# Two-layer backbone with convolution, recurrent and attention mixers and routed experts

A Trainium2 kernel in Tile, and a series of changes to it. Each change is traced through the code, then its result is given.

The kernel runs two layers over 256 latent and 256 context tokens, each with a mixer, a normalisation, a router and a set of 16 experts, and the second layer computes experts for the latent tokens only. Most weights arrive by DMA through `Feeder`, which splits them into high and low parts so that TensorE can multiply them in `F32R`. In `moe_latent` the experts other than 0 and 1 are ordered by load: four places hold 128 slots, the other twelve hold 64 slots and stack high and low parts on the 128 partitions, which the `fold` matmul later adds. Tokens beyond an expert's capacity go through `overflow`, a conditional block that reads `XN` and writes `YD` in DRAM. The framework derives the semaphores from tile accesses, and `in_order` adds edges that keep the traced order of each engine in `ENGINES` inside the expert loop.

## The inputs

The reference program's inputs, by name, type and shape:

~~~text
x: float32 [1, 256, 1024]
c: float32 [1, 1024]
ctx: float32 [1, 256, 1024]
c_ctx: float32 [1024]
ada_w: float32 [2, 1024, 6144]
ada_b: float32 [2, 6144]
norm_mix_g: float32 [2, 1024]
norm_ffn_g: float32 [2, 1024]
w_out: float32 [2, 1024, 1024]
ab_w_in: float32 [1, 1024, 2048]
a_dw_w: float32 [1, 31, 512]
a_dw_b: float32 [1, 512]
a_ln_g: float32 [1, 512]
a_ln_b: float32 [1, 512]
b_conv_w: float32 [1, 4, 512]
b_conv_b: float32 [1, 512]
b_gate_w: float32 [1, 2, 2, 4, 128, 128]
b_gate_b: float32 [1, 2, 2, 512]
b_lambda: float32 [1, 2, 512]
cd_w_in: float32 [1, 1024, 3072]
c_conv_w: float32 [1, 3, 512]
d_rpb: float32 [1, 8, 15, 31]
router_w: float32 [1024, 16]
router_bias: float32 [16]
moe_w_gate: float32 [2, 16, 1024, 512]
moe_w_up: float32 [2, 16, 1024, 512]
moe_w_down: float32 [2, 16, 512, 1024]
final_g: float32 [1024]
~~~

## The kernel

This version passes the check below. Parts that the changes do not touch are left out, as marked.

~~~python
from collections import deque
from contextlib import ExitStack, contextmanager
import concourse.bass as bass
from concourse import mybir
F32 = mybir.dt.float32
F32R = mybir.dt.float32r
BF = mybir.dt.bfloat16
I32 = mybir.dt.int32
AF = mybir.ActivationFunctionType
OP = mybir.AluOpType
AX = mybir.AxisListType
D = 1024
SEQ = 256
CTX = 256
NE = 16
FF = 512
EPS = 1e-6
NH = 8
HD = 64
NTMP = 5
RAWA, NHL = 3, 8
RAWB0, RAWB1, RAWC0 = 7, 4, 1
RAWM0, RAWM1 = 1, 0
BOOST = 300
POOL_CONV = (3,)
POOL_ACT, NCM = 1, 2
ADA_IN_0 = 2
FIRST = 7
XADD = lambda r, nh, i: "G"
HADD = lambda last, nh, i, n: not last or nh and i % 2 and i < n - 1
DIAG = lambda n: n % 2
ADA_E1 = 0
ROUTE_STEPS = {4: {3: "C0", 5: "L0 C1", 7: "L1 C2"}, 2: {3: "C0"}}
ROUTE_ORDER = {4: "X00 C3 L2 L3 X01", 2: "L0 C1 X00 L1"}
PMADD = "GGG"
PVADD = "VVV"
GBOOST = 0
XSTEPS = {4: ("10", "11", ""), 2: ("01", "", "")}
PRE_ADA = 4
LAG_E = 2
POOL_TAPS = 0
PE_TAPS = 16
LN_A, LN_B, LN_C = 0, 2, 2
RP_POS = 1
HOLD = 4
ADA_PRE = 3
ADA_V, ADA_G, ADA_E, ADA_1 = 1, 1, 2, 1
LAG = 2
BIG = (0, 1, 4, 9)
PL_A, PL_B, PL_C = (), (), ()
PL_S = 0
# ... lines 52 to 55 left out
ENGINES = [getattr(mybir.EngineType, e) for e in ("PE", "Activation", "DVE", "Pool")]
MARKS = []
class Feeder:
    def __init__(self, tc, pool):
# ... lines 60 to 65 left out
        self.ada, self.na, self.ns, self.pool_lo = None, 0, 0, 0
    def add(self, src, inner, columns=False):
        self.todo.append((src, inner, columns))
    def slots(self):
        return RAWA + sum(x[1] for x in (self.extra, self.extra2) if x)
    def raw_tile(self, stream=False):
        self.n += 1
        turn = self.n % self.slots()
        if stream and self.extra2 and not self.only and turn >= self.slots() - self.extra2[1]:
            return self.extra2[0].tile([128, 2048], F32, name="rawy", tag="rawy", bufs=self.extra2[1])
        if stream and self.extra and (turn < self.extra[1] or self.only):
            return self.extra[0].tile([128, 2048], F32, name="rawx", tag="rawx", bufs=self.extra[1])
        return self.pool.tile([128, 2048], F32, name="raw", tag="raw", bufs=RAWA)
    def ada_tile(self):
        self.na += 1
        if not self.ada or self.na % (2 * self.ada[1]) >= self.ada[1]:
            return self.raw_tile(True)
        return self.ada[0].tile([128, 2048], F32, name="rawm", tag="rawm", bufs=self.ada[1])
# ... lines 84 to 100 left out
    def pair(self):
        self.np += 1
        if self.hl and self.np % (NHL // 2 + self.hl[1]) < self.hl[1]:
            return [self.hl[0].tile([128, 1024], F32R, name="hlx", tag="hlx", bufs=2 * self.hl[1]) for _ in range(2)]
        return [self.pool.tile([128, 1024], F32R, name="hl", tag="hl", bufs=NHL) for _ in range(2)]
# ... lines 106 to 129 left out
    def split(self):
        while len(self.ready) < self.ahead and (self.part or self.loaded or self.todo):
            self.one()
            self.one()
    def get(self):
        self.split()
        return self.ready.popleft()
def backbone_kernel(tc, x, c, ctx, c_ctx, ada_w, ada_b, norm_mix_g, norm_ffn_g, w_out,
# ... lines 138 to 141 left out
    with ExitStack() as es:
        pool = es.enter_context(tc.tile_pool(name="persist", bufs=1))
        psum = es.enter_context(tc.tile_pool(name="psum", bufs=1, space=bass.MemoryType.PSUM))
        dram = es.enter_context(tc.tile_pool(name="dram", bufs=1, space=bass.MemoryType.DRAM))
        _body(tc, nc, pool, psum, dram, locals())
def _body(tc, nc, pool, psum, dram, a):
    dbg = a["dbg"] or {}
    V, S, G, T, Q = nc.vector, nc.scalar, nc.gpsimd, nc.tensor, nc.sync
    MARKS.clear()
    def mark(label, ins):
        MARKS.append((label, ins.ins.name))
    def dump(name, ap):
        if name in dbg:
            Q.dma_start(dbg[name], ap.bitcast(F32) if ap.dtype == F32R else ap)
    def dump_h(name):
        if name in dbg:
            Q.dma_start(dbg[name], H)
    def open_pool(name, side=None):
        cm = tc.tile_pool(name=name, bufs=1, reuse_waits="tile", **({"side": side} if side else {}))
        return cm, cm.__enter__()
    def close_pool(cm):
        cm.__exit__(None, None, None)
    XENG = {"V": V, "G": G}
    @contextmanager
    def in_order():
        cur = nc.cur_bb
        traced = cur.bb.instructions
        first = len(traced)
        yield
        assert nc.cur_bb is cur
        prev = {}
        for i in traced[first:]:
            if i.engine in ENGINES:
                if i.engine in prev:
                    tc.add_manual_dep(i, prev[i.engine].name, mybir.DependencyInfo(
                        mybir.DependencyClass.NoSync, mybir.DependencyReason.DATA), reason="in_order")
                prev[i.engine] = i
    feed = Feeder(tc, pool)
    turns = [0, True]
    def bank(hold=False):
        turns[0] ^= 1
        side = "psb" if hold or turns[1] and turns[0] else "psa"
        return psum.tile([128, 512], F32, name=side, tag=side, bufs=4)
    def tmp(n=512, dt=F32):
        return pool.tile([128, 512], dt, name="tmp", tag="tmp", bufs=NTMP)[:, :n]
    ident = pool.tile([128, 128], F32, name="ident")
    G.memset(ident, 0.0)
    G.affine_select(out=ident, in_=ident, pattern=[[-1, 128]], base=0, channel_multiplier=1,
                    compare_op=OP.not_equal, fill=1.0)
    CR = tmp()
    Q.dma_start(CR[0:8, :128], a["c"].rearrange("o (k p) -> (o k) p", p=128))
    Q.dma_start(CR[8:16, :128], a["c_ctx"].rearrange("(k p) -> k p", p=128))
    H = pool.tile([128, 4, D], F32, name="H")
    def load_h():
        for r, nm in enumerate(("x", "ctx")):
            Q.dma_start(H[:, 2 * r:2 * r + 2], a[nm][0].rearrange("(t p) d -> p t d", p=128))
    def Hh(i, nh):
        return H[:, i, 512 * nh:512 * nh + 512]
    def Hi(i):
        return H[:, i]
    PRa, PRb = tmp(), tmp()
    prow = {}
    def rows_of(dst, items):
        n = 0
        for name, ap in items:
            Q.dma_start(dst[n:n + ap.shape[0], :128], ap)
            prow[name] = n
            n += ap.shape[0]
    def tr(ap, o=1):
        return ap.rearrange("(k p) -> k p", p=128) if o == 1 else ap
    rows_of(PRa, (("gmix", a["norm_mix_g"].rearrange("l (k p) -> (l k) p", p=128)),
                  ("ada_b0", a["ada_b"][0, 0:2048].rearrange("(k p) -> k p", p=128)),
                  ("ada_b1", a["ada_b"][1, 0:2048].rearrange("(k p) -> k p", p=128))))
    load_h()
    V.memset(PRb[:, :128], 0.0)
    def late_params():
        rows_of(PRb, (("a_dw_b", a["a_dw_b"].rearrange("o (k p) -> (o k) p", p=128)),
                      ("a_ln_g", a["a_ln_g"].rearrange("o (k p) -> (o k) p", p=128)),
                      ("a_ln_b", a["a_ln_b"].rearrange("o (k p) -> (o k) p", p=128)),
                      ("b_conv_w", a["b_conv_w"].rearrange("o t (k p) -> (o t k) p", p=128)),
                      ("b_conv_b", a["b_conv_b"].rearrange("o (k p) -> (o k) p", p=128)),
                      ("b_gate_b", a["b_gate_b"].rearrange("o d g (k p) -> (o d g k) p", p=128)),
                      ("b_lam", a["b_lambda"].rearrange("o d (k p) -> (o d k) p", p=128))))
        for nm in ("a_dw_b", "a_ln_g", "a_ln_b", "b_conv_w", "b_conv_b", "b_gate_b", "b_lam"):
            prow[nm] += 48
        Q.dma_start(PRb[:124, 128:256], a["a_dw_w"].rearrange("o t (k p) -> (o t k) p", p=128))
        Q.dma_start(PRb[:12, 256:384], a["c_conv_w"].rearrange("o t (k p) -> (o t k) p", p=128))
        for l in range(2):
            row_params(l)
        Q.dma_start(RW, a["router_w"].rearrange("(k p) e -> p k e", p=128))
        Q.dma_start(RB, a["router_bias"].unsqueeze(0).broadcast_to([128, NE]))
    RW = pool.tile([128, 8, NE], F32, name="RW")
    RB = pool.tile([128, NE], F32, name="RB")
    RM_ = pool.tile([128, 2, 8, NE], F32, name="RWm")
    CB = pool.tile([128, 2, NE], F32, name="CB")
    def router_prep(layer):
        A = Am[layer]
        sh2 = pool.tile([128, 8, 2], F32, name="sh2", tag="sh2", bufs=1)
        for t in range(2):
            pt = bank()
            for kk in range(4):
                T.transpose(pt[:, 128 * kk:128 * kk + 128], A[:, t, 128 * kk:128 * kk + 128], ident)
            v = pt.rearrange("p (kk j r) -> p kk j r", kk=4, j=4)
            for j in range(2):
# ... lines 246 to 254 left out
        cb2 = pool.tile([128, NE], F32, name="cb2", tag="cb2", bufs=1)
        V.tensor_copy(cb2[:2], pc[:2, 64:64 + NE])
        for r in range(2):
            T.matmul(pc[:, NE * r:NE * r + NE], ident[:2, r:r + 1].broadcast_to([2, 128]), cb2[:2], start=True, stop=True)
        V.tensor_copy(CB, pc[:, :2 * NE].rearrange("p (r e) -> p r e", r=2))
    onesm = pool.tile([128, 128], F32, name="onesm")
    G.memset(onesm, 1.0 / 512.0)
    half = pool.tile([128, 1], F32, name="half")
    G.memset(half, -0.5)
    gsum = pool.tile([128, 32], F32, name="gsum")
    V.tensor_tensor(gsum, ident[:, 0:32], ident[:, 32:64], OP.add)
    V.tensor_tensor(gsum, gsum, ident[:, 64:96], OP.add)
    V.tensor_tensor(gsum, gsum, ident[:, 96:128], OP.add)
    def ada_unit(layer, t, i):
        s = feed.ada_tile()
# ... lines 270 to 277 left out
    Am = [pool.tile([128, 2, 512], F32, name=f"Am{l}") for l in range(2)]
    def row_params(layer):
        src = a["ada_b"][layer].rearrange("(t j n) -> j t n", t=3, j=4)
        for r in range(2):
            Q.dma_start(Am[layer][r::32], src[:, 1:3])
    V.memset(Am[0], 0.0)
    V.memset(Am[1], 0.0)
    condT = pool.tile([128, 8, 32], F32, name="condT")
# ... lines 286 to 290 left out
    def ada_mm(pa, s, k):
        for j in range(4):
            r = T.matmul(pa[32 * j:32 * j + 32], condT[:, k], s[:, 512 * j:512 * j + 512], start=k == 0, stop=k == 7)
        return r
    class Ada:
        def __init__(self, layer, t):
            self.layer, self.t, self.k, self.pa, self.q, self.fin = layer, t, 0, None, deque(), None
        def load(self, n=1):
            for _ in range(n):
                k = self.k + len(self.q)
                if k < 8:
                    self.q.append(ada_unit(self.layer, self.t, k))
# ... lines 303 to 322 left out
        def finish(self):
# ... lines 324 to 326 left out
            if t == 2:
                GF = tmp()
# ... lines 329 to 333 left out
    ss = pool.tile([128, 8], F32, name="ss")
    rs = pool.tile([128, 4], F32, name="rs")
# ... lines 336 to 343 left out
    PRT = pool.tile([128, 128], F32, name="PRT")
    DWT = pool.tile([128, 136], F32, name="DWT")
    def param(name, i=0):
        return PRT[:, prow[name] + i:prow[name] + i + 1]
    SCs = [pool.tile([128, 8, 2], F32, name=f"SC{l}") for l in range(2)]
    SHs = [pool.tile([128, 8, 2], F32, name=f"SH{l}") for l in range(2)]
# ... lines 350 to 371 left out
    def xhl(nT, k):
        o = 1024 * (k % 2)
        return nT[k // 2][:, o:o + 512], nT[k // 2][:, o + 512:o + 1024]
    def proj_k(pt, nT, wp, k):
        whi, wlo = (w.rearrange("p (k f) -> p k f", f=128) for w in wp)
        xh, xl = xhl(nT, k)
        for m, (l, r) in enumerate(((whi[:, k], xh), (whi[:, k], xl), (wlo[:, k], xh))):
            ins = T.matmul(pt, l, r, start=k == 0 and m == 0, stop=k == 7 and m == 2)
        return ins
    def proj(nT, wp):
        pt = bank()
        for k in range(8):
            ins = proj_k(pt, nT, wp, k)
        mark("proj", ins)
        return pt
    def norm_T(layer, pl, ada=None, each=None):
# ... lines 388 to 391 left out
        SC, SH = SCs[layer], SHs[layer]
        nT = [pl.tile([128, 2048], F32R, name="nT", tag="nT", bufs=4) for _ in range(4)]
# ... lines 394 to 415 left out
    def split_to(dst_hi, dst_lo, src, eng=G):
        S.activation(dst_hi, src, AF.Copy)
        eng.tensor_tensor(dst_lo, src, dst_hi.bitcast(F32), OP.subtract)
# ... lines 419 to 425 left out
    def vg_unit(g):
        feed.add(tuple(abw[:, :, 512 * b + 128 * g:512 * b + 128 * g + 128] for b in range(2)), 256, True)
    def half_unit(b):
        for h in range(2):
            feed.add(abw[:, :, 512 * b + 256 * h:512 * b + 256 * h + 256], 256, True)
    ada00 = Ada(0, 0)
    vg_unit(3)
    def load_ada(n):
        feed.extra, feed.only = (P0, FIRST), True
        ada00.load(n)
        feed.extra, feed.only = None, False
# ... lines 437 to 451 left out
        def __init__(self, n):
            self.n, self.wps, self.pts = n, None, None
        def __call__(self, nT, k):
            if self.wps is None:
                self.wps = [feed.get() for _ in range(self.n)]
                self.pts = [bank() for _ in range(self.n)]
            for wp, pt in zip(self.wps, self.pts):
                proj_k(pt, nT, wp, k)
# ... lines 460 to 470 left out
    SP8 = pool.tile([128, 8], F32, name="SP8")
    NSP8 = pool.tile([128, 8], F32, name="NSP8")
    w8 = pool.tile([128, 4, 8], F32, name="w8")
# ... lines 474 to 491 left out
    def ada_fill(n):
        for _ in range(n):
            if pend:
                pend[0].step()
                if pend[0].k == 8:
                    pend.popleft()
    def seg(ap):
        return ap.rearrange("p (s t) -> p s t", s=2)
    ups = PW.tile([128, 2304], F32, name="ups", tag="ups", bufs=1)
# ... lines 501 to 510 left out
    u2 = PW.tile([128, 2048], F32, name="u2", tag="u2", bufs=1)
    def taps(g, eng, ts):
        dst = seg(u2[:, 512 * g:512 * g + 512])
        for t in ts:
# ... lines 515 to 518 left out
            elif eng is G:
                m_ = seg(PR_.tile([128, 512], F32, name="cm", tag="cm", bufs=1))
# ... lines 521 to 526 left out
    def taps_pe(g, ts):
        pt = bank()
        diag = PR_.tile([128, 2048], F32, name="diag", tag="iv", bufs=1)
# ... lines 530 to 538 left out
    vl = PR_.tile([128, 2048], F32, name="vl", tag="vl", bufs=1)
    gws = [None, None]
    def load_gates(d):
        gws[d] = PR_.tile([128, 2, 4, 128], F32, name="gw", tag="gw", bufs=1)
        Q.dma_start(gws[d], a["b_gate_w"][0, d].rearrange("g n k j -> k g n j"))
    ubs = [PR_.tile([128, 2, 260], F32, name="ub")]
# ... lines 545 to 563 left out
    def lru_gates(d):
        rg[d] = PR_.tile([128, 2048], F32, name="rg", tag="rg", bufs=1)
        iv[d] = PR_.tile([128, 2048], F32, name="iv", tag="iv", bufs=1)
        th[d] = PR_.tile([128, 2048], F32, name="th", tag="th", bufs=2)
# ... lines 568 to 595 left out
    def lru(d):
        if d:
            load_gates(1)
        lru_gates(d)
        lru_coeff(d)
        lru_scan(d)
# ... lines 602 to 605 left out
    gg = PR_.tile([128, 2048], F32, name="gg", tag="vl", bufs=1)
# ... lines 607 to 610 left out
    def row_bc(A, third, j0, r, nh):
        pb = bank()
        c0 = 32 * (j0 + nh) + r
        T.matmul(pb, ident[:, c0:c0 + 1].broadcast_to([128, 128]), A[:, third - 1], start=True, stop=True)
        return pb
    def gates(A, gb, ntile):
        nr = (ntile + 1) // 2
        for r in range(nr):
            for nh in range(2):
                S.activation(gb[:, 1024 * r + 512 * nh:1024 * r + 512 * nh + 512], row_bc(A, 1, 0, r, nh), AF.Copy)
# ... lines 621 to 677 left out
    mT = [(PM if i % 2 else PL).tile([128, 2048], F32R, name=f"mT{i}") for i in range(4)]
# ... lines 679 to 684 left out
    gb = PW.tile([128, 2304], F32, name="gb", tag="ups", bufs=1)
# ... lines 686 to 700 left out
    feed.load()
    out1 = out_proj(gb, m_of, 4, 1, False)
    score = pool.tile([128, 4, NE], F32, name="score")
    selt = pool.tile([128, 4, NE], F32, name="selt")
    xts = {}
    def columns(i, junk, last):
        for k4 in range(2):
            pt = bank()
            for k in range(4):
                T.transpose(pt[:, 128 * k:128 * k + 128], Hi(i)[:, 128 * (4 * k4 + k):128 * (4 * k4 + k) + 128], ident)
            (V.tensor_copy if k4 and last else S.copy)(xts[i][:, 512 * k4:512 * k4 + 512], pt)
        rstd(i, junk)
    def logits(i):
        plg = bank()
        for k in range(8):
            T.matmul(plg[:, :NE], xts[i][:, 128 * k:128 * k + 128], RM_[:, i // 2, k], start=k == 0, stop=k == 7)
        V.scalar_tensor_tensor(selt[:, i], plg[:, :NE], rs[:, i:i + 1], CB[:, i // 2], OP.mult, OP.add)
        if i == 0:
            S.activation(score[:, 0, 0:1], selt[:, 0, 0:1], AF.Sigmoid)
    XN = dram.tile([512, D], F32, name="XN")
    xns = {}
    def normed(layer, r, nh):
        A, xn = Am[layer], xns[r]
        psc, psh = row_bc(A, 2, 0, r, nh), row_bc(A, 1, 2, r, nh)
        engs = [XADD(r, nh, i) for i in range(2)]
        if G in [XENG[c] for c in engs]:
            sh = tmp()
            S.activation(sh, psh, AF.Copy)
        for i in range(2):
            t = x_ = xn[:, D * i + 512 * nh:D * i + 512 * nh + 512]
            if layer:
                t = tmp()
                x_ = xn[:, D * i:D * i + D].rearrange("q (k p) -> q p k", k=8)[:, 64 * nh:64 * nh + 64]
            V.scalar_tensor_tensor(t, Hh(2 * r + i, nh), rs[:, 2 * r + i:2 * r + i + 1], psc, OP.mult, OP.mult)
            b_ = sh if engs[i] == "G" else psh
            if layer:
                t, b_ = (w.rearrange("q (p k) -> q p k", k=8) for w in (t, b_))
            XENG[engs[i]].tensor_tensor(x_, t, b_, OP.add)
        if nh and layer == 0:
            for i in range(2):
                Q.dma_start(XN[128 * (2 * r + i):128 * (2 * r + i) + 128], xn[:, D * i:D * i + D])
    def out_route(layer, gb, m_of, ntile, junk, prep=None):
        def do(steps):
# ... lines 744 to 759 left out
    def more(n):
        for _ in range(n):
            next(out1, None)
    more(LN_A)
    pm = bank()
    if PMADD:
        us_ = tmp()
        PMADD_E = {"G": G, "V": V}
# ... lines 768 to 785 left out
    for i in range(4):
        for g, sq in enumerate(sqs):
            T.matmul(pvar[:, i:i + 1], sq[:, 128 * i:128 * i + 128], onesm[:, 0:1], start=g == 0, stop=g == len(sqs) - 1)
    V.tensor_scalar(rs, pvar[:, :4], EPS, None, OP.add)
    G.tensor_tensor(rs, rs, half.broadcast_to([128, 4]), OP.pow)
    sd = tmp()
    for i in range(4):
        V.tensor_scalar(sd[:, 128 * i:128 * i + 128], ident, rs[:, i:i + 1], 512.0, OP.mult, OP.mult)
    more(LN_C)
    prs = bank()
# ... lines 796 to 806 left out
    for r in (1, 0):
        xns[r] = PN.tile([128, 2048], F32, name=f"xn{r}")
    x2 = PW.tile([128, 2048], F32, name="xcol", tag="u2", bufs=1)
# ... lines 810 to 820 left out
    iota = pool.tile([128, 128], F32, name="iota")
    G.iota(iota, pattern=[[1, 128]], base=0, channel_multiplier=0, allow_small_or_imprecise_dtypes=True)
    tri = pool.tile([128, 128], BF, name="tri")
    G.memset(tri, 1.0)
    G.affine_select(out=tri, in_=tri, pattern=[[1, 128]], base=0, channel_multiplier=-1, compare_op=OP.is_gt, fill=0.0)
    oneb = pool.tile([128, 128], BF, name="oneb")
    G.memset(oneb, 1.0)
    lowm = pool.tile([128, 4, 4], F32, name="lowm")
# ... lines 829 to 831 left out
    pcol = pool.tile([128, 2], F32, name="pcol")
    G.iota(pcol[:, 0:1], pattern=[[0, 1]], base=0, channel_multiplier=1, allow_small_or_imprecise_dtypes=True)
    G.iota(pcol[:, 1:2], pattern=[[0, 1]], base=0, channel_multiplier=2, allow_small_or_imprecise_dtypes=True)
    RM = pool.tile([128, 4, NE, 8], BF, name="RM")
# ... lines 836 to 840 left out
    YD = dram.tile([1024, D], F32, name="YD")
    rank = pool.tile([128, 4, NE], F32, name="rank")
    mask = pool.tile([128, 4, NE], F32, name="mask")
    maskb = pool.tile([128, 4, NE], BF, name="maskb")
    wts = pool.tile([128, 4, NE], F32, name="wts")
    posm = pool.tile([128, 4, NE], F32, name="posm")
    gsc = pool.tile([128, 4, 4], F32, name="gsc")
    grk = pool.tile([128, 4, 4], F32, name="grk")
    wsum = pool.tile([128, 4], F32, name="wsum")
    disp = pool.tile([128, NE, 3], F32, name="disp")
    dispi = pool.tile([128, NE, 2], I32, name="dispi")
    cnt = pool.tile([128, NE + 1], F32, name="cnt")
    cnti = pool.tile([128, NE + 1], I32, name="cnti")
    toff = pool.tile([128, 4], F32, name="toff")
    for i in range(4):
        G.memset(toff[:, i:i + 1], 4096.0 - 128.0 * i)
    odisp = pool.tile([128, 4], F32, name="odisp")
    one = pool.tile([128, 1], F32, name="one")
    odispi = pool.tile([128, 2], I32, name="odispi")
    opos = pool.tile([128, 4], F32, name="opos")
# ... lines 861 to 870 left out
    def overflow(layer, nt, pl, pos, prepare=None, expert=None, finish=None):
        top = 128 * nt if layer == 0 else 128 * nt + 64
        rv = nc.values_load(cnti[0:1, NE:NE + 1], min_val=0, max_val=top)
        with tc.If(rv > 128):
            if layer:
                wt, xy, xh = (feed.raw_tile(True) for _ in range(3))
                xg, y = xy[:, :D], xy[:, D:]
                xs, hid, hT = [xh[:, :512], xh[:, 512:1024]], xh[:, 1024:1536], xh[:, 1536:]
                prepare(y)
            else:
                wt = pl.tile([128, 2048], F32, name="wt", tag="xt", bufs=2)
                xg = pl.tile([128, D], F32, name="xgo", tag="y", bufs=3)
                y = pl.tile([128, D], F32, name="yo", tag="y", bufs=3)
                xs, hid, hT = [tmp(), tmp()], tmp(), tmp()
            w = [wt[:, :1024], wt[:, 1024:]]
            G.memset(xg, 0.0)
            pm = pool.tile([128, 4, 128], BF, name="pm", tag="pm", bufs=2)
            b_ = [bank() for _ in range(4)]
            with tc.For_i(0, NE, 1) as e:
                re = nc.values_load(cnti[0:1, bass.ds(e, 1)], min_val=0, max_val=top)
                we = expert(e) if expert else e
                for q in range(1, nt if layer == 0 else nt + 1):
                    with tc.If(re > 128 * q):
                        V.tensor_scalar(opos[:, :nt], pos[:, :nt, bass.ds(e, 1)].rearrange("p t o -> p (t o)"), -128.0 * q,
                                        None, OP.add)
                        V.tensor_tensor(pm[:, :nt], iota.unsqueeze(1).broadcast_to([128, nt, 128]),
                                        opos[:, :nt].unsqueeze(2).broadcast_to([128, nt, 128]), OP.is_equal)
                        pd = b_[2]
                        for i in range(nt):
                            T.matmul(pd[:, :8], pm[:, i], RM[:, i, bass.ds(e, 1)].rearrange("p o c -> p (o c)"),
# ... lines 901 to 903 left out
                        V.tensor_scalar(odispi, odisp[:, 0:2], 4096.0, None, OP.add)
                        G.indirect_dma_start(out=xg, out_offset=None, in_=XN,
                                             in_offset=bass.IndirectOffsetOnAxis(ap=odispi[:, 1:2], axis=0),
                                             bounds_check=128 * nt - 1, oob_is_err=False)
                        for k in range(8):
                            T.transpose(b_[2 + k // 4][:, 128 * (k % 4):128 * (k % 4) + 128], xg[:, 128 * k:128 * k + 128] if layer else xg[:, k::8], ident)
                        V.tensor_copy(xs[0], b_[2])
                        V.tensor_copy(xs[1], b_[3])
                        for b, nm in ((0, "moe_w_gate"), (1, "moe_w_up")):
                            wsrc = a[nm][layer][bass.ds(we, 1)].rearrange("o (p k) f -> p (o k) f", p=128)
                            for h in range(4):
                                Q.dma_start(w[h % 2].rearrange("p (k f) -> p k f", f=512), wsrc[:, 2 * h:2 * h + 2])
                                for k in (2 * h, 2 * h + 1):
                                    T.matmul(b_[b], xs[k // 4][:, 128 * (k % 4):128 * (k % 4) + 128],
                                             w[h % 2][:, 512 * (k % 2):512 * (k % 2) + 512], start=k == 0, stop=k == 7)
                        S.activation(hid, b_[0], AF.Silu)
                        V.tensor_tensor(hid, hid, b_[1], OP.mult)
                        for k in range(4):
                            T.transpose(b_[3][:, 128 * k:128 * k + 128], hid[:, k::4], ident)
                        V.tensor_copy(hT, b_[3])
                        wsrc = a["moe_w_down"][layer][bass.ds(we, 1)].rearrange("o (p k) n -> p (o k) n", p=128)
                        for k in range(4):
                            Q.dma_start(w[k % 2], wsrc[:, k:k + 1].rearrange("p k n -> p (k n)"))
                            for nh in range(2):
                                T.matmul(b_[nh], hT[:, 128 * k:128 * k + 128], w[k % 2][:, 512 * nh:512 * nh + 512],
                                         start=k == 0, stop=k == 3)
                        for nh in range(2):
                            V.tensor_scalar(y[:, 512 * nh:512 * nh + 512], b_[nh], odisp[:, 2:3], None, OP.mult)
                        G.indirect_dma_start(out=YD, out_offset=bass.IndirectOffsetOnAxis(ap=odispi[:, 0:1], axis=0),
                                             in_=y, in_offset=None, bounds_check=256 * nt - 1, oob_is_err=False)
            if finish:
                finish([wt, xh])
    def route(layer, nt):
        n_ = nt
        def xsteps(n):
            for st in XSTEPS[nt][n].split():
                normed(layer, int(st[0]), int(st[1]))
# ... lines 941 to 962 left out
        for i in range(n_):
            T.matmul(pp_[:, NE * i:NE * i + NE], tri, maskb[:, i], start=True, stop=i == 0)
            for i2 in range(i):
                T.matmul(pp_[:, NE * i:NE * i + NE], oneb, maskb[:, i2], start=False, stop=i2 == i - 1)
        V.tensor_scalar(rk, rk, 0.5, pcol[:, 1:2], OP.is_gt, OP.add)
        V.tensor_copy(RM[:, :n_, :, 0], rk)
# ... lines 969 to 971 left out
    def moe(layer, nt, pl, before_tail=None):
        A = Am[layer]
        n_ = nt
        xgs = [pl.tile([128, D], F32, name="xg", tag="xg", bufs=2) for _ in range(2)]
        xsteps, se, sc, mk, rk = route(layer, nt)
        def slots(e):
            pm_ = pool.tile([128, 4, 128], BF, name="pm", tag="pm", bufs=2)[:, :n_]
            V.tensor_tensor(pm_, iota.unsqueeze(1).broadcast_to([128, n_, 128]),
                            posm[:, :n_, e:e + 1].broadcast_to([128, n_, 128]), OP.is_equal)
            return pm_
        def pick(e, pm_, c0, c1):
            pd = bank()
            for i in range(n_):
                T.matmul(pd[:, c0:c1], pm_[:, i], RM[:, i, e, c0:c1], start=i == 0, stop=i == n_ - 1)
            return pd
# ... lines 987 to 992 left out
        def weight(e, pd):
            V.tensor_reduce(disp[:, e, 2:3], pd[:, 4:7], AX.X, OP.add)
        def dispatch(e):
            pd = pick(e, slots(e), 0, 8)
            gather(e, pd)
            weight(e, pd)
        def scatter(e, y):
            G.indirect_dma_start(out=YD, out_offset=bass.IndirectOffsetOnAxis(ap=dispi[:, e, 0:1], axis=0),
                                 in_=y, in_offset=None, bounds_check=256 * nt - 1, oob_is_err=False)
        def xT(e):
            s = pl.tile([128, 2048], F32R, name="xT", tag="xt", bufs=2)
# ... lines 1004 to 1053 left out
        for e in range(NE):
            if e == NE - 4:
                zero = pl.tile([128, D], F32, name="zero", tag="y", bufs=3)
# ... lines 1057 to 1086 left out
            if e == NE - 1:
                gbs = [pl.tile([128, D], F32, name="gb", tag="xg", bufs=2) for _ in range(nt // 2)]
# ... lines 1089 to 1108 left out
            if e < NE - 2:
                y = pl.tile([128, D], F32, name="y", tag="y", bufs=3)
# ... lines 1111 to 1113 left out
            else:
                if e == NE - 2:
                    yy = [pl.tile([128, D], F32R, name="yy", tag="y", bufs=3) for _ in range(2)]
                else:
                    yt = pl.tile([128, 2048], F32R, name="yt", tag="xt", bufs=2)
# ... lines 1119 to 1126 left out
        for e in (NE - 2, NE - 1):
            dcol = pool.tile([128, 4], F32, name="dcol", tag="dcol", bufs=2)
            V.tensor_scalar(dcol[:, :nt], toff[:, :nt], disp[:, e, 1:2], None, OP.add)
            PT = tmp(dt=F32R)
# ... lines 1131 to 1152 left out
    def split_weights(n_, wt):
        for q in range(3):
            V.tensor_copy(RM[:, :n_, :, 4 + q], wt)
            if q < 2:
                V.tensor_tensor(wt, wt, RM[:, :n_, :, 4 + q], OP.subtract)
    def count(n_):
        pcn = bank()
        for i in range(n_):
            T.matmul(pcn[:, :NE], oneb, maskb[:, i], start=i == 0, stop=i == n_ - 1)
        V.tensor_copy(cnt[:, :NE], pcn[:, :NE])
    def moe_latent(pl, xn):
        layer, nt = 1, 2
        A = Am[1]
        cap = [128 if j in BIG else 64 for j in range(NE)]
        small = [j for j in range(NE) if j not in BIG]
        at = [0] * NE
# ... lines 1169 to 1172 left out
        iota2 = pl.tile([128, 128], F32, name="iota2")
        G.iota(iota2.rearrange("p (a s) -> p a s", a=2), pattern=[[0, 2], [1, 64]], base=0, channel_multiplier=0,
               allow_small_or_imprecise_dtypes=True)
        fold = pl.tile([128, 64], F32, name="fold")
        V.tensor_tensor(fold, ident[:, :64], ident[:, 64:], OP.add)
        rcol = pl.tile([128, NE], F32, name="rcol")
        for j in range(NE):
            G.memset(rcol[:, j:j + 1], float(at[j]))
        kc = pl.tile([128, NE], F32, name="kc")
# ... lines 1182 to 1184 left out
        RMS = pl.tile([128, 2, NE, 2], F32, name="RMS")
        toffs = pl.tile([128, 2], F32, name="toffs")
# ... lines 1187 to 1189 left out
        wd = pl.tile([128, NE, 2], F32, name="wd")
        dcol = pl.tile([128, NE, 2], F32, name="dcol")
        posS = pl.tile([128, 2, NE], F32, name="posS")
        posO = pl.tile([128, 2, NE], F32, name="posO")
        order = pl.tile([128, NE], F32, name="order")
        orderi = pl.tile([128, NE], I32, name="orderi")
        perm = pl.tile([128, NE, NE], F32, name="perm")
        xsteps, se, sc, mk, rk = route(layer, nt)
        xsteps(2)
        def places(unit, pos):
            n = len(unit)
            PG = pl.tile([128, 512], F32, name="PG", tag="PG", bufs=2)[:, :256 * n].rearrange("p (i k s) -> p i k s", i=2, k=n)
            ref = iota if n == 1 else iota2
            V.tensor_tensor(PG, ref.unsqueeze(1).unsqueeze(1).broadcast_to([128, 2, n, 128]),
                            pos[:, :2, unit[0]:unit[0] + n].unsqueeze(3).broadcast_to([128, 2, n, 128]), OP.is_equal)
            return PG
        def collect(unit, PG, k4):
            pt = bank()
            for k in range(4):
                for i in range(2):
                    T.matmul(pt[:, 128 * k:128 * k + 128], xn[:, D * i + 128 * (4 * k4 + k):D * i + 128 * (4 * k4 + k) + 128],
                             PG[:, i, 0] if len(unit) == 1 else PG[:, i, :, 0:64], start=i == 0, stop=i == 1)
            return pt
        def split_operand(unit, pt, s, k4):
            if len(unit) == 1:
                hi, lo = (s[:, o + 512 * k4:o + 512 * k4 + 512] for o in (0, 1024))
                src = pt
            else:
                v = s.rearrange("p (e k q s) -> p e k q s", e=2, k=8, q=2)[:, :, 4 * k4:4 * k4 + 4]
                hi, lo = (v[:, :, :, q].rearrange("p e k s -> p k e s") for q in range(2))
                src = pt.rearrange("p (k e s) -> p k e s", k=4, e=2)
            S.activation(hi, src, AF.Copy)
            V.tensor_tensor(lo, src, hi.bitcast(F32), OP.subtract)
        def info(j, PG):
# ... lines 1224 to 1228 left out
        def operand():
            return pl.tile([128, 2048], F32R, name="xT", tag="xt", bufs=2)
        PGs = [places(unit, posm) for unit in units[:2]]
        V.tensor_scalar(one, PGs[0][:, 0, 0, 0:1], 0.0, 1.0, OP.mult, OP.add)
        s = operand()
        for k4 in range(2):
            split_operand(units[0], collect(units[0], PGs[0], k4), s, k4)
        feed.gate, feed.boost = one, GBOOST
        feed.split()
# ... lines 1238 to 1250 left out
        def ordered(dst, src):
            big = tmp().rearrange("p (i a b) -> p i a b", i=2, a=NE)
            V.tensor_tensor(big, perm.unsqueeze(1).broadcast_to([128, 2, NE, NE]),
                            src.unsqueeze(2).broadcast_to([128, 2, NE, NE]), OP.mult)
            V.tensor_reduce(dst, big, AX.X, OP.add)
        ordered(posS, posm[:, :2])
        ordered(RMS[:, :, :, 1], weights_of(nt, sc))
        def number(j):
            return nc.values_load(orderi[0:1, j:j + 1], engines=[mybir.EngineType.SP], min_val=0, max_val=NE - 1)
        for j in range(1, NE):
            if j > 1:
                add_part(layer, j, "gate", number)
            if j + 1 < NE:
                add_part(layer, j + 1, "up", number)
            add_part(layer, j, "down", number if j > 1 else None)
        sq1 = tmp()[:, :256].rearrange("p (a b) -> p a b", a=NE)
        V.tensor_tensor(sq1, perm, cnt[:, :NE].unsqueeze(1).broadcast_to([128, NE, NE]), OP.mult)
        V.tensor_reduce(cnt[:, :NE], sq1, AX.X, OP.add)
        room = pl.tile([128, NE], F32, name="room")
        for j in range(NE):
            G.memset(room[:, j:j + 1], 128.0 - cap[j])
        V.tensor_tensor(cnt[:, :NE], cnt[:, :NE], room, OP.add)
        V.tensor_reduce(cnt[:, NE:], cnt[:, :NE], AX.X, OP.max)
        V.tensor_copy(cnti, cnt)
        def prepare(z):
            G.memset(z, 0.0)
            for i in range(2):
                Q.dma_start(XN[128 * i:128 * i + 128], xn[:, D * i:D * i + D])
            for i in range(4):
                Q.dma_start(YD[128 * i:128 * i + 128], z)
# ... lines 1281 to 1284 left out
        def finish(tiles):
            for i in range(2):
# ... lines 1287 to 1290 left out
                V.tensor_tensor(Hi(i), Hi(i), ys[:, :D], OP.add)
        turns[1] = False
        acc = [[bank(True) for _ in range(2)] for _ in range(2)]
        def combine(j, PT, y):
            for i in range(2):
                for nh in range(2):
                    for q in range(2):
                        ins = T.matmul(acc[i][nh], PT[:, 128 * i:128 * i + 128], y[:, D * q + 512 * nh:D * q + 512 * nh + 512],
                                       start=j == 0 and q == 0, stop=j == NE - 1 and q == 1)
            return ins
        def passes(st, outs, n):
            per = 3 - len(outs)
            for k in range(n * per):
                if k % per == 0:
                    hi, lo = feed.get()
                parts = st(k)
                mm = [(parts[0], hi), (parts[0], lo)] + [(x_, hi) for x_ in parts[1:]]
                for m, (l, w_) in enumerate(mm):
                    for o, po in enumerate(outs):
                        c0 = 512 * (k % per + o)
                        ins = T.matmul(po, l, w_[:, c0:c0 + 512], start=k == 0 and m == 0,
                                       stop=k == n * per - 1 and m == len(mm) - 1)
            return ins
# ... lines 1314 to 1316 left out
        def parts_of(j):
            n, c = unit_of[j]
            s = ops[n]
            if len(units[n]) == 1:
                return lambda k: (s[:, 128 * k:128 * k + 128], s[:, 1024 + 128 * k:1024 + 128 * k + 128])
            return lambda k: (s[:, 1024 * c + 128 * k:1024 * c + 128 * k + 128],)
        def up(j):
            pu = bank()
            mark(f"u{j}", passes(parts_of(j), [pu], 4))
            return pu
        def evacuate(pu, apart):
            us = tmp()
            if apart:
                S.activation(us.rearrange("q (k p) -> q p k", k=4), pu.rearrange("q (p k) -> q p k", k=4), AF.Copy)
            else:
                S.activation(us, pu, AF.Copy)
            return us
        def split(n):
            for _ in range(n):
                feed.one()
        def expert(j, us, done):
# ... lines 1338 to 1340 left out
            if more:
                ops.append(operand())
                pts = [collect(units[n + 1], PGs[n + 1], k4) for k4 in range(2)]
            if c == 0:
                for c2, j2 in enumerate(unit):
                    info(j2, PGs[n][:, :, c2])
            for k4 in range(2):
                split(1)
                if more:
                    split_operand(units[n + 1], pts[k4], ops[n + 1], k4)
            pg = bank()
            passes(parts_of(j), [pg], 4)
            split(1)
            ph = bank()
            small = len(unit) == 2
            if small:
                gs = evacuate(pg, True)
                split(3)
                for k in range(4):
                    T.matmul(ph[:, 256 + 64 * k:320 + 64 * k], us[:, 128 * k:128 * k + 128], fold, start=True, stop=True)
                if done:
                    combine(*done)
                for k in range(4):
                    T.matmul(ph[:, 64 * k:64 * k + 64], gs[:, 128 * k:128 * k + 128], fold, start=True, stop=True)
                sl_, hd = tmp(256), tmp(256)
                S.activation(sl_, ph[:, :256], AF.Silu)
                V.tensor_tensor(hd, sl_, ph[:, 256:], OP.mult)
                hT = s[:, 1024 * c:1024 * c + 512].rearrange("p (k q s) -> p k q s", k=4, q=2)
                hi, lo, src = hT[:, :, 0], hT[:, :, 1], hd.rearrange("p (k s) -> p k s", k=4)
            else:
                sl_ = tmp()
                S.activation(sl_, pg, AF.Silu)
                V.tensor_tensor(sl_, sl_, us, OP.mult)
                split(3)
                if done:
                    combine(*done)
                for k in range(4):
                    T.transpose(ph[:, 128 * k:128 * k + 128], sl_[:, k::4], ident)
                hi, lo, src = s[:, 0:512], s[:, 1024:1536], ph
            if j + 1 < NE:
                pu = up(j + 1)
            split(1)
            S.activation(hi, src, AF.Copy)
            V.tensor_tensor(lo, src, hi.bitcast(F32), OP.subtract)
            PT = pl.tile([128, 256], F32R, name="PT", tag="PT", bufs=2)
            V.tensor_tensor(PT.rearrange("p (i t) -> p i t", i=2), iota.unsqueeze(1).broadcast_to([128, 2, 128]),
                            dcol[:, j].unsqueeze(2).broadcast_to([128, 2, 128]), OP.is_equal)
            split(2)
            if j + 1 < NE:
                us = evacuate(pu, cap[j + 1] == 64)
            if c == len(unit) - 1 and len(PGs) < min(n + 3, len(units)):
                PGs.append(places(units[len(PGs)], posS))
            pd = [bank(), bank()]
            passes(parts_of(j), pd, 4)
            split(3)
            y = pl.tile([128, 2048], F32R, name="y", tag="y", bufs=1)
            for nh, pb in enumerate(pd):
                h_, l_ = y[:, 512 * nh:512 * nh + 512], y[:, D + 512 * nh:D + 512 * nh + 512]
                S.activation(h_, pb, AF.Copy, scale=wd[:, j, 1:2])
                V.scalar_tensor_tensor(l_, pb, wd[:, j, 1:2], h_.bitcast(F32), OP.mult, OP.subtract)
            return us, (j, PT, y)
        done = None
        with in_order():
            us = evacuate(up(0), False)
            split(AHEAD_1)
            for j in range(NE - 1):
                us, done = expert(j, us, done)
            gf = feed.raw_tile(True)
            gb, fg = gf[:, :D], gf[:, D:]
            G.dma_start(fg, a["final_g"].unsqueeze(0).broadcast_to([128, D]))
            for nh in range(2):
                S.activation(gb[:, 512 * nh:512 * nh + 512], row_bc(A, 2, 2, 0, nh), AF.Copy)
        overflow(layer, nt, pl, posO, prepare,
                 lambda e: nc.values_load(orderi[0:1, bass.ds(e, 1)], min_val=0, max_val=NE - 1), finish)
        with in_order():
            us, done = expert(NE - 1, us, done)
        combine(*done)
        for i in range(2):
            for nh in range(2):
                t = tmp()
                V.tensor_tensor(t, acc[i][nh], gb[:, 512 * nh:512 * nh + 512], OP.mult)
                ins = (V if nh else G).tensor_tensor(Hh(i, nh), Hh(i, nh), t, OP.add)
        mark("moe", ins)
        turns[1] = True
# ... lines 1425 to 1427 left out
    def cblk(col0):
        for h in range(2):
            feed.add(cdw[:, :, col0 + 256 * h:col0 + 256 * h + 256], 256, True)
    ada10 = Ada(1, 0)
    def prepare_mixer1():
        feed.only = True
        ada10.load(ADA_PRE)
        feed.only = False
    def mixer1_weights():
        cblk(2048)
# ... lines 1438 to 1458 left out
    nT = norm_T(1, PL, ada10)
    feed.extra, feed.only = None, False
    mixer1_weights()
    feed.load()
    close_pool(cmX)
    cmG, PG = open_pool("bias", "right")
    Gb = PG.tile([128, NH, 6, 64], F32, name="Gb")
    def gb_of(h):
        return Gb[:, h]
    def position_bias():
        RP = dram.tile([NH * 15, 128], F32, name="RP")
# ... lines 1470 to 1503 left out
    kT = PR_.tile([128, 2048], F32, name="kT")
# ... lines 1505 to 1507 left out
    qz = PR_.tile([128, 2048], F32, name="qz")
# ... lines 1509 to 1517 left out
    vv = PR_.tile([128, 2048], F32, name="vv")
# ... lines 1519 to 1531 left out
    mT = [PM.tile([128, 2048], F32R, name="m1T", tag="xm", bufs=2) for _ in range(2)]
    def mhl(k):
        o = 512 * (k % 4)
        return mT[k // 4][:, o:o + 256], mT[k // 4][:, o + 256:o + 512]
    pTs, probs = {}, {}
    def attend(h, i):
# ... lines 1538 to 1542 left out
        mx = pool.tile([128, 4], F32, name="mx", tag="mx", bufs=4)
        V.tensor_reduce(mx[:, 0:1], ps, AX.X, OP.max, negate=True)
        p_ = PR_.tile([128, 512], F32, name="pp", tag="pp", bufs=3)
# ... lines 1546 to 1549 left out
    def turn(h, i):
        if i == 0:
            pTs[h] = PR_.tile([128, 1024], F32, name="pT", tag="pT", bufs=2).rearrange("p (t q) -> p t q", t=4)
# ... lines 1553 to 1567 left out
    cpads = PR_.tile([128, 4, 260], F32, name="cpads")
# ... lines 1569 to 1625 left out
    gb = pg.tile([128, 1024], F32, name="gb")
    gates(Am[1], gb, 2)
    xns[0] = PN.tile([128, 2048], F32, name="xn")
    x2 = pg.tile([128, 2048], F32, name="xcol")
# ... lines 1630 to 1632 left out
    out_route(1, gb, mhl, 2, pg.tile([128, 512], F32, name="sq"))
# ... lines 1634 to 1647 left out
_INS = ['x', 'c', 'ctx', 'c_ctx', 'ada_w', 'ada_b', 'norm_mix_g', 'norm_ffn_g', 'w_out', 'ab_w_in', 'a_dw_w', 'a_dw_b',
        'a_ln_g', 'a_ln_b', 'b_conv_w', 'b_conv_b', 'b_gate_w', 'b_gate_b', 'b_lambda', 'cd_w_in', 'c_conv_w', 'd_rpb',
        'router_w', 'router_bias', 'moe_w_gate', 'moe_w_up', 'moe_w_down', 'final_g']
_OUTS = [((1, 256, 1024), 'float32')]
def kernel(**inputs):
# ... lines 1653 to 1659 left out
    for name in _INS:
        v = _np.ascontiguousarray(inputs[name])
        arrays[f"in_{name}_dram"] = v
        args.append(nc.dram_tensor(f"in_{name}_dram", v.shape, _mybir.dt.from_np(v.dtype), kind="ExternalInput").ap())
    for i, (shape, dtype) in enumerate(_OUTS):
        dt = _mybir.dt.from_np(_np.dtype(dtype))
        args.append(nc.dram_tensor(f"out_{i}_dram", shape, dt, kind="ExternalOutput").ap())
# ... lines 1667 to 1671 left out
~~~

## The check

Each version is built for the chip and then run in the instruction-level simulator with its race detector on. The run must end, and the outputs must be finite and agree with the reference within bounds. A version can fail by a data race (a PSUM bank conflict among them), a semaphore race, a deadlock, NaN or inf, wrong values, a read of memory that it has not written, or a refusal by the build. The simulator fills memory that was never written with NaN and refuses most reads of bytes that still belong to an earlier tile. Tile gives a tile its slot at its first write; tiles of one tag take their slots in the order in which the code first writes them, while other ready work may be reordered; a deadlock over slots is found when the kernel is built.

## Change 1, to the kernel above

~~~diff
--- before.py
+++ after.py
@@ -213,7 +213,7 @@
                   ("ada_b0", a["ada_b"][0, 0:2048].rearrange("(k p) -> k p", p=128)),
                   ("ada_b1", a["ada_b"][1, 0:2048].rearrange("(k p) -> k p", p=128))))
     load_h()
-    V.memset(PRb[:, :128], 0.0)
+    V.memset(PRb, 0.0)
     def late_params():
         rows_of(PRb, (("a_dw_b", a["a_dw_b"].rearrange("o (k p) -> (o k) p", p=128)),
                       ("a_ln_g", a["a_ln_g"].rearrange("o (k p) -> (o k) p", p=128)),
@@ -727,15 +727,9 @@
             sh = tmp()
             S.activation(sh, psh, AF.Copy)
         for i in range(2):
-            t = x_ = xn[:, D * i + 512 * nh:D * i + 512 * nh + 512]
-            if layer:
-                t = tmp()
-                x_ = xn[:, D * i:D * i + D].rearrange("q (k p) -> q p k", k=8)[:, 64 * nh:64 * nh + 64]
-            V.scalar_tensor_tensor(t, Hh(2 * r + i, nh), rs[:, 2 * r + i:2 * r + i + 1], psc, OP.mult, OP.mult)
-            b_ = sh if engs[i] == "G" else psh
-            if layer:
-                t, b_ = (w.rearrange("q (p k) -> q p k", k=8) for w in (t, b_))
-            XENG[engs[i]].tensor_tensor(x_, t, b_, OP.add)
+            x_ = xn[:, D * i + 512 * nh:D * i + 512 * nh + 512]
+            V.scalar_tensor_tensor(x_, Hh(2 * r + i, nh), rs[:, 2 * r + i:2 * r + i + 1], psc, OP.mult, OP.mult)
+            XENG[engs[i]].tensor_tensor(x_, x_, sh if engs[i] == "G" else psh, OP.add)
         if nh and layer == 0:
             for i in range(2):
                 Q.dma_start(XN[128 * (2 * r + i):128 * (2 * r + i) + 128], xn[:, D * i:D * i + D])
@@ -906,7 +900,7 @@
                                              in_offset=bass.IndirectOffsetOnAxis(ap=odispi[:, 1:2], axis=0),
                                              bounds_check=128 * nt - 1, oob_is_err=False)
                         for k in range(8):
-                            T.transpose(b_[2 + k // 4][:, 128 * (k % 4):128 * (k % 4) + 128], xg[:, 128 * k:128 * k + 128] if layer else xg[:, k::8], ident)
+                            T.transpose(b_[2 + k // 4][:, 128 * (k % 4):128 * (k % 4) + 128], xg[:, k::8], ident)
                         V.tensor_copy(xs[0], b_[2])
                         V.tensor_copy(xs[1], b_[3])
                         for b, nm in ((0, "moe_w_gate"), (1, "moe_w_up")):
@@ -1207,7 +1201,7 @@
             pt = bank()
             for k in range(4):
                 for i in range(2):
-                    T.matmul(pt[:, 128 * k:128 * k + 128], xn[:, D * i + 128 * (4 * k4 + k):D * i + 128 * (4 * k4 + k) + 128],
+                    T.matmul(pt[:, 128 * k:128 * k + 128], xn[:, D * i + 4 * k4 + k:D * i + D:8],
                              PG[:, i, 0] if len(unit) == 1 else PG[:, i, :, 0:64], start=i == 0, stop=i == 1)
             return pt
         def split_operand(unit, pt, s, k4):
@@ -1324,12 +1318,9 @@
             pu = bank()
             mark(f"u{j}", passes(parts_of(j), [pu], 4))
             return pu
-        def evacuate(pu, apart):
+        def evacuate(pu):
             us = tmp()
-            if apart:
-                S.activation(us.rearrange("q (k p) -> q p k", k=4), pu.rearrange("q (p k) -> q p k", k=4), AF.Copy)
-            else:
-                S.activation(us, pu, AF.Copy)
+            S.activation(us, pu, AF.Copy)
             return us
         def split(n):
             for _ in range(n):
@@ -1354,14 +1345,15 @@
             ph = bank()
             small = len(unit) == 2
             if small:
-                gs = evacuate(pg, True)
+                gs = tmp()
+                S.activation(gs, pg, AF.Copy)
                 split(3)
                 for k in range(4):
-                    T.matmul(ph[:, 256 + 64 * k:320 + 64 * k], us[:, 128 * k:128 * k + 128], fold, start=True, stop=True)
+                    T.matmul(ph[:, 256 + 64 * k:320 + 64 * k], us[:, k::4], fold, start=True, stop=True)
                 if done:
                     combine(*done)
                 for k in range(4):
-                    T.matmul(ph[:, 64 * k:64 * k + 64], gs[:, 128 * k:128 * k + 128], fold, start=True, stop=True)
+                    T.matmul(ph[:, 64 * k:64 * k + 64], gs[:, k::4], fold, start=True, stop=True)
                 sl_, hd = tmp(256), tmp(256)
                 S.activation(sl_, ph[:, :256], AF.Silu)
                 V.tensor_tensor(hd, sl_, ph[:, 256:], OP.mult)
@@ -1387,7 +1379,7 @@
                             dcol[:, j].unsqueeze(2).broadcast_to([128, 2, 128]), OP.is_equal)
             split(2)
             if j + 1 < NE:
-                us = evacuate(pu, cap[j + 1] == 64)
+                us = evacuate(pu)
             if c == len(unit) - 1 and len(PGs) < min(n + 3, len(units)):
                 PGs.append(places(units[len(PGs)], posS))
             pd = [bank(), bank()]
@@ -1401,7 +1393,7 @@
             return us, (j, PT, y)
         done = None
         with in_order():
-            us = evacuate(up(0), False)
+            us = evacuate(up(0))
             split(AHEAD_1)
             for j in range(NE - 1):
                 us, done = expert(j, us, done)
~~~

The change stores layer 1's `xn`, `us` and `gs` in natural column order, makes their readers use strided slices, and widens the memset of `PRb`. Two things are to be checked: whether every layer 1 reader of `xn`, including `overflow` through `XN`, selects the columns its weight rows expect, and whether the `us` and `gs` slices that meet `fold` name the same hidden columns, in the order the down weights expect.

`normed` now writes `x_ = xn[:, D * i + 512 * nh:D * i + 512 * nh + 512]` in both layers, so column c holds feature c. `collect` reads `xn[:, D * i + 4 * k4 + k:D * i + D:8]`: with K = 4·k4 + k, features 8p + K. By the Trainium skill (TensorE: Matmul & The Clock Gate) the stationary operand enters transposed, so 8p + K lands on partition p. The removed rearrange stored 8p + K at 128K + p and read block K, so the operand is unchanged. `prepare` copies whole rows to `XN`, and `xg[:, k::8]` meets `"o (p k) f -> p (o k) f"`, row 8p + k. Both reads match.

`us` and `gs` are plain copies of `pu` and `pg`. `us[:, k::4]` and `gs[:, k::4]` both name hidden columns 4q + k, so `hd` multiplies equal columns. The large branch feeds its down passes from `sl_[:, k::4]`, the same order.

`V.memset(PRb, 0.0)` stands before `def late_params`, so the loads overwrite its zeros.

Verdict: it passes the check.

Result: the version passed the check.

## Change 2, on top of change 1

~~~diff
--- before.py
+++ after.py
@@ -213,7 +213,7 @@
                   ("ada_b0", a["ada_b"][0, 0:2048].rearrange("(k p) -> k p", p=128)),
                   ("ada_b1", a["ada_b"][1, 0:2048].rearrange("(k p) -> k p", p=128))))
     load_h()
-    V.memset(PRb, 0.0)
+    V.memset(PRb[:, :128], 0.0)
     def late_params():
         rows_of(PRb, (("a_dw_b", a["a_dw_b"].rearrange("o (k p) -> (o k) p", p=128)),
                       ("a_ln_g", a["a_ln_g"].rearrange("o (k p) -> (o k) p", p=128)),
@@ -1353,7 +1353,7 @@
                 if done:
                     combine(*done)
                 for k in range(4):
-                    T.matmul(ph[:, 64 * k:64 * k + 64], gs[:, k::4], fold, start=True, stop=True)
+                    T.matmul(ph[:, 64 * k:64 * k + 64], gs[:, 128 * k:128 * k + 128], fold, start=True, stop=True)
                 sl_, hd = tmp(256), tmp(256)
                 S.activation(sl_, ph[:, :256], AF.Silu)
                 V.tensor_tensor(hd, sl_, ph[:, 256:], OP.mult)
~~~

The change limits the memset of `PRb` to its first 128 columns and makes the `fold` matmuls read `gs` in contiguous blocks of 128 columns. Two things are to be checked: whether every later read of `PRb[:, 128:384]` stays within rows that the loads in `late_params` write, and whether `gs[:, 128 * k:128 * k + 128]` holds the same hidden columns as `us[:, k::4]`.

`late_params` writes `PRb[:124, 128:256]` and `PRb[:12, 256:384]`, and `DWT` has 136 = 124 + 12 columns. The memset line is again the one of the printed kernel, and the version it starts from altered no other line that names `PRb`. The reads therefore meet the same written bytes as in a kernel that passes the check. This place holds.

`S.activation(gs, pg, AF.Copy)` leaves hidden column f at position f. The slice `gs[:, 128 * k:128 * k + 128]` thus puts gate column 128k + q on partition q. `evacuate(pu)` is also a plain copy, and `us[:, k::4]` puts up column 4q + k there. The two agree only where 127k = 3q, that is k = 0, q = 0 and k = 3, q = 127.

In the other 510 of 512 columns, `V.tensor_tensor(hd, sl_, ph[:, 256:], OP.mult)` multiplies the gate of one hidden unit by another's up value. `cap` is 64 for 12 of 16 experts. `combine` adds their products into `acc`, which reaches `H`: finite, wrong output.

Verdict: it gives wrong values.

Result: the version gave wrong values.

~~~text
output 0 (1, 256, 1024): relative error 1.216e-01 (under 2e-2 is asked for); farthest at (0, 148, 200): 2.1518325805664062 for 0.33117762207984924
~~~

## Change 3, to the kernel above

~~~diff
--- before.py
+++ after.py
@@ -1354,10 +1354,11 @@
             ph = bank()
             small = len(unit) == 2
             if small:
-                gs = evacuate(pg, True)
+                gs = tmp()
+                S.activation(gs, pg, AF.Copy)
                 split(3)
                 for k in range(4):
-                    T.matmul(ph[:, 256 + 64 * k:320 + 64 * k], us[:, 128 * k:128 * k + 128], fold, start=True, stop=True)
+                    T.matmul(ph[:, 256 + 64 * k:320 + 64 * k], us[:, k::4], fold, start=True, stop=True)
                 if done:
                     combine(*done)
                 for k in range(4):
~~~

The change fills `gs` with a plain copy of `pg` and makes the first group of `fold` matmuls read `us` with a stride of 4. Two things are to be checked: whether the layout `evacuate` gives `us` for a small expert makes `us[:, k::4]` block `k` of the hidden columns, and whether `gs[:, 128 * k:128 * k + 128]` holds that same block after the plain copy.

`us = evacuate(pu, cap[j + 1] == 64)` still passes `apart` as true for a small expert. It copies `"q (p k) -> q p k"` into `"q (k p) -> q p k"`, so position 128m + p of `us` holds hidden column 4p + m. Reading `us[:, k::4]` visits positions 4q + k, where m = q // 32 and p = 4(q % 32) + k. The column met is 16(q % 32) + 4k + q // 32. Block k would be 4q + k, so the stride is applied to an already separated layout.

`S.activation(gs, pg, AF.Copy)` leaves `gs` in natural order, and `gs[:, 128 * k:128 * k + 128]` gives column 128k + q. At k = 0, q = 1 the gate is column 1 and the up value column 16, while the order 4q + k used by the large branch in `sl_[:, k::4]` calls for column 4.

`V.tensor_tensor(hd, sl_, ph[:, 256:], OP.mult)` therefore multiplies unrelated columns and hands them to the wrong down rows. `cap` is 64 for 12 of 16 experts, and `combine` carries their finite, wrong products into the output.

Verdict: it gives wrong values.

Result: the version gave wrong values.

~~~text
output 0 (1, 256, 1024): relative error 1.308e-01 (under 2e-2 is asked for); farthest at (0, 176, 36): -1.433308720588684 for 0.3738875687122345
~~~
